# A change to a kernel

A Trainium2 kernel in raw Bass. Each change is traced through the code before it is run; then its result is given, and at the end why.

## The inputs

From the reference program:

~~~python
D_MODEL = 2048
BATCH = 1
SEQ = 256
DEPTH = 2
DEC_BATCH = 8
DEC_SEQ = 8
PAST_LEN = 256
PAGE_SIZE = 128
N_EVEN = (DEPTH + 1) // 2
N_ODD = DEPTH // 2
W_LRU = D_MODEL // 2
H_LRU = 16
BLK_LRU = W_LRU // H_LRU
CONV_LRU = 4
LRU_C = 8.0
H_ATT = 8
DV = (D_MODEL // 2) // H_ATT
DH = DV // 2
W_ATT = H_ATT * DV
W_IN_EVEN = 3 * W_ATT + 2 * W_LRU
W_OUT_EVEN = W_ATT + W_LRU
W_SC = D_MODEL
SC_CONV = 3
D_FF = 4 * D_MODEL
ROPE_THETA = 10000.0
RMS_EPS = 1e-6
Q_BLOCK = 128
NEG_INF = -1e30
kernel_name = "hybrid_rglru_diffattn_shortconv_decode_step"
~~~

The reference program's inputs, by name, type and shape:

~~~text
x_prompt: float32 [1, 256, 2048]
x_sample: float32 [8, 8, 2048]
cache_k: float32 [1, 20, 128, 8, 128]
cache_v: float32 [1, 20, 128, 8, 128]
state_lru_h: float32 [1, 8, 1024]
state_lru_conv: float32 [1, 8, 3, 1024]
state_sconv: float32 [1, 8, 2, 2048]
page_table: int32 [8, 2]
c_prompt: float32 [1, 2048]
c_sample: float32 [8, 2048]
norm_mix: float32 [2, 2048]
norm_mlp: float32 [2, 2048]
ada_mix_w: float32 [2, 2048, 6144]
ada_mix_b: float32 [2, 6144]
ada_mlp_w: float32 [2, 2048, 6144]
ada_mlp_b: float32 [2, 6144]
mlp_w1: float32 [2, 2048, 8192]
mlp_w2: float32 [2, 8192, 2048]
w_in_even: float32 [1, 2048, 5120]
w_out_even: float32 [1, 2048, 2048]
lru_conv_w: float32 [1, 4, 1024]
lru_conv_b: float32 [1, 1024]
lru_wa: float32 [1, 16, 64, 64]
lru_ba: float32 [1, 16, 64]
lru_wx: float32 [1, 16, 64, 64]
lru_bx: float32 [1, 16, 64]
lru_lam: float32 [1, 1024]
q_norm: float32 [1, 64]
k_norm: float32 [1, 64]
lambda_q1: float32 [1, 64]
lambda_k1: float32 [1, 64]
lambda_q2: float32 [1, 64]
lambda_k2: float32 [1, 64]
subln: float32 [1, 128]
w_in_odd: float32 [1, 2048, 6144]
sconv_w: float32 [1, 3, 2048]
w_out_odd: float32 [1, 2048, 2048]
~~~

## The kernel

This version passes the check below. Parts that the changes do not touch are left out, as marked.

~~~python
from contextlib import ExitStack, contextmanager
import numpy as np
import concourse.bass as bass
from concourse import mybir
F32 = mybir.dt.float32
F32R = mybir.dt.float32r
I32 = mybir.dt.int32
ALU = mybir.AluOpType
ACT = mybir.ActivationFunctionType
AX_X = mybir.AxisListType.X
P = 128
D = 2048
KT = D // P
# ... lines 14 to 16 left out
NC = 1 + NB
# ... lines 18 to 20 left out
FF = 8192
BLOCKS = FF // D
# ... lines 23 to 98 left out
    def up(self, n=1):
        self.off += n
        return self.now
@contextmanager
def looped(eng, lo, hi, per):
    if hi - lo == 1:
        yield lo
        return
    before = [(t, t.base, t.off) for t in per]
    with eng.Fori(lo, hi) as i:
        for t, base, off in before:
            t.base, t.off = base + i * per[t], off - lo * per[t]
        yield i
    for t, base, off in before:
        added = t.off - (off - lo * per[t])
        assert added == per[t], f"a turn adds {added}, not {per[t]}"
        t.base, t.off = base, off + (hi - lo) * per[t]
def trunk_kernel(nc, A, O):
    with ExitStack() as ctx:
# ... lines 118 to 130 left out
        TILE = 4 * T
# ... lines 132 to 135 left out
        RU = region(2 * KT * TILE)
        u_hi = at("u_hi", RU, [P, KT, T], F32R)
        u_lo = at("u_lo", RU + KT * TILE, [P, KT, T], F32R)
# ... lines 139 to 144 left out
        wide_later = at("wide_later", RW, [P, WIDE, D])
# ... lines 146 to 180 left out
        xtok = at("xtok", RH, [P, 3, D])
# ... lines 182 to 186 left out
        srow = at("srow", RH + 24576, [16, D])
        ytok = at("ytok", RH, [P, 3, D])
# ... lines 189 to 198 left out
        a_qn = at("a_qn", RH + 24576 + 7680, [P, 2, T])
        a_t1 = at("a_t1", RH + 24576 + 10240, [P, 2, T])
        a_t2 = at("a_t2", RH + 24576 + 12800, [P, 2, T])
        p_s = at("p_s", RM, [P, 2, 2, 384])
        p_t = at("p_t", RM + 6144, [P, 2, 384])
        s_kT = at("s_kT", RM, [P, H, PAST])
        s_q = at("s_q", RM + 8192, [P, H, 32])
        s_s = at("s_s", RM + 12800, [P, T])
        s_pt = at("s_pt", RH + 8192, [P, 3, H, 32])
        l_x2 = at("l_x2", RM, [P, 2, T])
        g_tmp = at("g_tmp", RM + 2 * TILE, [P, 2, T])
        l_a = at("l_a", RM + 4 * TILE, [P, 2, T])
        l_m = at("l_m", RM + 6 * TILE, [P, 2, T])
        l_d = at("l_d", RM + 8 * TILE, [P, 2, T])
        wgate = at("wgate", RU + 16 * TILE, [P, 2, LT, P])
        lrow = at("lrow", RM, [36, WL])
        l_g = at("l_g", RM + 4096, [P, 2, 2, T])
        l_b = at("l_b", RM + 10 * TILE, [P, 2, NB])
        srow_out = at("srow_out", RM, [18, D])
# ... lines 218 to 224 stand in the diff
            return wide_first[:, n] if n < FIRST - 2 else narrow[:, 2 * n - 2 * (FIRST - 2):2 * n - 2 * (FIRST - 2) + 2, :]
        narrow_row = narrow.rearrange("p k n -> p (k n)")
        def C(name, rows=P):
            return const[0:rows, COL[name][0]:COL[name][1]]
        def p_sum(r):
            return aux[:, 0, SEQ * r:SEQ * r + SEQ]
        def qk_tile(i):
            return 8 + i if i < 8 else i - 8
        def tok_bank(n):
            return (mm[:, 2, 0, :], aux[:, 0, :])[n % 2]
        def V(name, n=0):
            return vec[:, ROW[name] + n:ROW[name] + n + 1]
        names = set()
        def sems(text):
            out = [sem(n) for n in text.split()]
            assert not names & set(text.split())
            names.update(text.split())
            return out if len(out) > 1 else out[0]
        landed = [sem(f"landed{s}") for s in range(SLOTS)]
# ... lines 244 to 251 left out
        wide_used, narrow_used = sems("wide_used narrow_used")
# ... lines 253 to 255 left out
        vec_steps = sems("vec_steps")
# ... lines 257 to 261 left out
        ada_copied, fold_done, ada_turned, mod_ready = sems("ada_copied fold_done ada_turned mod_ready")
# ... lines 263 to 275 left out
        o_sq, o_ms, o_log, o_root, o_ready = sems("o_sq o_ms o_log o_root o_ready")
        gate_zero, gate_in = sems("gate_zero gate_in")
        l_conv, l_gates, l_tr, l_t, l_root, l_stage, l_rowT, l_row = sems("l_conv l_gates l_tr l_t l_root l_stage l_rowT l_row")
        g_poly, g_tanh = sems("g_poly g_tanh")
        y_val, y_hi = sems("y_val y_hi")
        c_copied = sem("c_copied")
        st_rowT, st_row = sems("st_rowT st_row")
        yt_t, y_even, y_odd = sems("yt_t y_even y_odd")
        stored = sems("stored")
        block = ctx.enter_context(nc.Block())
        def slab(W, row, col):
            def at_chunk(s):
                return W[row + 512 * s:row + 512 * (s + 1), bass.ds(col, COLS)].rearrange("(k p) n -> p k n", p=P)
            return at_chunk
        def ada_slab(W, k, col):
            return W[256 * k:256 * (k + 1), bass.ds(col, GCOLS)].rearrange("(k p) n -> p k n", p=P)
        def ada_burst(W, k, col):
            return W[P * k:P * (k + 4), bass.ds(col, GCOLS)].rearrange("(k p) n -> p k n", p=P)
        def ada_rows(W, row, part):
            return W[bass.ds(row, P), bass.ds(part * D, D)]
# ... lines 296 to 302 stand in the diff
        OPENING = [0, 4, 1, 5, 2, 6, 3, 7, 8, 9]
        BURSTS = [2, 2, 1, 1, 1, 1, 0, 0]
        @block.sync
        def _(sp):
            K, KW, KN = Tally(), Tally(), Tally()
            def load(src):
                slot = K.off % SLOTS
                if not (isinstance(K.now, int) and K.now < SLOTS):
                    sp.wait_ge(lo_ready, K.now - 3)
                sp.dma_start(raw[:, slot, :, :], src).then_inc(landed[slot], 16)
                K.up()
            def load_quad(src):
                for s in range(SLOTS):
                    load(src(s))
            def ada_first(n):
                slot = n % FIRST
                if n >= FIRST:
                    sp.wait_ge(first_used, n - (FIRST - 1))
                sp.dma_start(first_slot(n), ada_slab(ADA[0], n % 8, OPENING[n // 8] * GCOLS)
                             ).then_inc(first_in[slot], 16)
            def ada_wide(a, part):
                for n in range(KT):
                    slot = KW.now % WIDE
                    if KW.now >= WIDE:
                        sp.wait_ge(wide_used, KW.now - (WIDE - 1))
                    sp.dma_start(wide_later[:, slot], ada_rows(ADA[a], P * n, part)).then_inc(wide_in[slot], 16)
                    KW.up()
            def ada_narrow(a, g, tiles):
                if not (isinstance(KN.now, int) and KN.now == 0):
                    sp.wait_ge(narrow_used, KN.now)
                sp.dma_start(narrow[:, :, :], ada_burst(ADA[a], tiles[0], g * GCOLS)).then_inc(narrow_in, 16)
                KN.up()
            def turn_with_ada(src1, a, g, after):
                sources = [src1(s) for s in range(SLOTS)]
                if after is not None:
# ... lines 338 to 342 left out
            def turn_with_part(src1, a, part, row, after):
                sources = [src1(s) for s in range(SLOTS)]
                if after is not None:
                    sources += [after(s) for s in range(SLOTS)]
                for n in range(4):
                    sp.wait_ge(narrow_used, KN.now)
                    sp.dma_start(narrow_row, ada_rows(ADA[a], row + P * n, part)).then_inc(narrow_in, 16)
                    KN.up()
                    for src in sources[2 * n:2 * n + 2]:
                        load(src)
            def matrix(W, pairs, first=0):
                with looped(sp, first, pairs, {K: 4}) as j:
                    load_quad(slab(W, 0, j * COLS))
            W_IN = A["w_in_even"][0]
            def w_in_turns(first, last, a, part, after):
                with looped(sp, first, last, {K: 8, KN: 4}) as j:
                    turn_with_part(slab(W_IN, 0, j * (2 * COLS) + COLS), a, part, j * (4 * P) - first * (4 * P),
                                   slab(W_IN, 0, (j + 1) * (2 * COLS)))
                turn_with_part(slab(W_IN, 0, last * (2 * COLS) + COLS), a, part, (last - first) * (4 * P), after)
# ... lines 362 to 364 left out
                ada_first(n)
            load(opening[0])
            ada_first(15)
            for c in range(1, 4):
                load(opening[c])
            n = 16
            for c in range(32):
                for _ in range(2 * BURSTS[c % 8]):
                    ada_first(n)
                    n += 1
                load(opening[c + 4])
            sp.wait_ge(first_used, 80 - 80 % FIRST)
            turn_with_ada(slab(W_IN, 0, COLS), 0, 10, slab(W_IN, 0, 2 * COLS))
            turn_with_ada(slab(W_IN, 0, 3 * COLS), 0, 11, slab(W_IN, 0, 4 * COLS))
            w_in_turns(2, 5, 1, 0, None)
            halves = [slab(A["w_out_even"][0], 0, j * COLS) for j in range(2)]
            for s in (2, 3):
                load(halves[0](s))
            for s in (2, 3):
# ... lines 384 to 390 stand in the diff
                    load(half(s))
            matrix(A["w_out_even"][0], 8, 2)
            def mlp_weights(layer):
                return A["mlp_w1"][layer], A["mlp_w2"][layer].rearrange("(b s k p) n -> b s p k n", b=BLOCKS, s=SLOTS, p=P)
            def inward(W2, b, j):
                return lambda s: W2[bass.ds(b, 1), s, :, :, bass.ds(j * COLS, COLS)].rearrange("o p k n -> p (o k) n")
            def feed_forward(layer, b):
                W1, W2 = mlp_weights(layer)
                with looped(sp, 0, KT // 2, {K: 4}) as j:
                    load_quad(slab(W1, 0, b * D + j * COLS))
                with looped(sp, 0, KT // 2, {K: 4}) as j:
                    load_quad(inward(W2, b, j))
            def feed_with_ada(b, a, part, after):
                W1, W2 = mlp_weights(0)
                with looped(sp, 0, 3, {K: 8, KN: 4}) as j:
                    turn_with_part(slab(W1, 0, b * D + j * (2 * COLS) + COLS), a, part, j * (4 * P),
# ... lines 407 to 421 stand in the diff
                    load_quad(slab(A["w_in_odd"][0], 0, end + (part * D - COLS)))
            matrix(A["w_out_odd"][0], 8)
            with looped(sp, 0, BLOCKS, {K: 64}) as b:
                feed_forward(1, b)
        @block.gpsimd
        def _(pool):
            stores = [0]
            def store(dst, src):
                pool.dma_start(dst, src).then_inc(stored, 16)
                stores[0] += 1
            pool.dma_start(ptab[:, :], A["page_table"].rearrange("(o a) c -> o (a c)", o=1)).then_inc(tab_in, 16)
            pool.wait_ge(first_used, 80)
            pool.memset(wgate[:, :, :, :], 0.0).then_inc(gate_zero, 1)
            pool.wait_ge(gate_zero, 1)
            for n, w in enumerate((A["lru_wa"], A["lru_wx"])):
                for half in range(2):
                    pool.dma_start(wgate[64 * half:64 * half + 64, n, :, 64 * half:64 * half + 64],
                                   w[0].rearrange("(t a) i j -> a i t j", a=2)[half]).then_inc(gate_in, 16)
            for n, (kp, ks, tok) in enumerate(((O["v_p"], O["v_s"], vtok), (O["k_p"], O["k_s"], ktok))):
# ... lines 441 to 482 left out
        def _(act):
            K, G, U, AG, AF, AN = Tally(), Tally(), Tally(), Tally(), Tally(), Tally()
            N = [0]
            fn = nc.scalar.activation
            def split(n=4):
                for _ in range(n):
                    slot = K.off % SLOTS
                    act.wait_ge(landed[slot], (K.now - slot) * 4 + 16)
                    if not (isinstance(K.now, int) and K.now < SLOTS):
                        act.wait_ge(chunk_used, K.now - 3)
                    fn(w_hi[:, slot], raw[:, slot], ACT.Copy).then_inc(hi_ready, 1)
                    K.up()
            def multiplied(ahead=4):
                act.wait_ge(chunk_used, K.now - ahead)
            def ada_out(opening=False):
                if opening:
                    act.wait_ge(first_used, AF.up(8))
                else:
                    act.wait_ge(narrow_used, AN.up(4))
                if not (isinstance(AG.now, int) and AG.now == 0):
                    act.wait_ge(fold_done, AG.now)
                fn(ares[:, :], acc, ACT.Copy).then_inc(ada_copied, 1)
                AG.up()
# ... lines 506 to 509 left out
            for n in range(2):
                half = slice(D // 2 * n, D // 2 * n + D // 2)
# ... lines 512 to 570 left out
            def root():
                act.wait_ge(sq_summed, N[0] + 1)
                fn(rstd[:, :], aux[:, 0, 0:T], ACT.Ln, scale=1.0 / D, bias=C("eps")).then_inc(norm_log, 1)
# ... lines 574 to 602 left out
            def rounds(n):
                with looped(act, 0, n, {K: 4}):
                    split()
            def mlp(last):
                def hidden(r, j, ahead=4):
# ... lines 608 to 610 left out
                    fn(u_hi[:, bass.ds(j, 2), :], mtmp[:, r], ACT.Copy).then_inc(u_hi_ready, 1)
                    U.up()
                def block_(ahead):
                    with looped(act, 0, 4, {K: 8, U: 2}) as i:
                        split()
                        hidden(0, i * 4)
                        split()
                        hidden(1, i * 4 + 2)
                    rounds(7 + ahead)
                with looped(act, 0, BLOCKS - last, {K: 64, U: 8}):
                    block_(1)
                if last:
                    block_(0)
# ... lines 624 to 725 left out
            fn(small[:, 1, 12:16], small[:, 1, 12:16], ACT.Exp, scale=-0.5).then_inc(s_root, 1)
            def mixed(n):
                first = 4 * n if n < 2 else 16 + 4 * n
                fn(h_hi[:, 4 * n:4 * n + 4, :], pj[:, first:first + 4, :], ACT.Copy).then_inc(y_hi, 1)
            def squared(i):
                if i >= 2:
                    act.wait_ge(o_ms, i - 1)
                fn(l_g[:, 0, i % 2, 0:SEQ], pj[:, i, 0:SEQ], ACT.Square).then_inc(o_sq, 1)
            def rooted(i):
                act.wait_ge(o_ms, i + 1)
                if i >= 2:
                    act.wait_ge(o_ready, i - 1)
                fn(l_g[:, 1, i % 2, 0:SEQ], (mm[:, 2, 1], aux[:, 0])[i % 2][:, 0:SEQ], ACT.Ln, scale=1.0 / DV,
                   bias=C("eps")).then_inc(o_log, 1)
                act.wait_ge(o_log, i + 1)
                fn(l_g[:, 1, i % 2, 0:SEQ], l_g[:, 1, i % 2, 0:SEQ], ACT.Exp, scale=-0.5).then_inc(o_root, 1)
            act.wait_ge(stored, 64)
            act.wait_ge(y_val, 4)
            mixed(2)
# ... lines 745 to 751 stand in the diff
            for i in range(1, H):
                if i + 1 < H:
                    squared(i + 1)
                rooted(i)
                if i in (2, 4):
                    split(1)
                if i == 4:
                    act.wait_ge(s_out, 1)
                    act.wait_ge(o_ready, 4)
                    mixed(0)
            split(2)
            act.wait_ge(o_ready, H)
            mixed(1)
            split(2)
            rounds(1)
            act.wait_ge(l_rowT, 1)
            fn(lrow[:, 0:512], mm[0:36, 2, 0, :], ACT.Copy)
            fn(lrow[:, 512:1024], aux[0:36, 0, :], ACT.Copy).then_inc(l_row, 1)
            rounds(6)
# ... lines 771 to 775 left out
            G.off = 44 + 8 + 32
            with looped(act, 0, KT // 2, {K: 12, G: 3}) as j:
# ... lines 778 to 781 left out
                G.up(3)
                act.wait_ge(pair_free, G.now + 2)
                fn(u_hi[:, bass.ds(j * 2, 2), :], mtmp[:, 1], ACT.Copy).then_inc(u_hi_ready, 1)
# ... lines 785 to 801 left out
        def _(dve):
            K, G, U, steps = Tally(), Tally(), Tally(), Tally()
            G.off = 2
# ... lines 805 to 811 left out
            def split(n=4):
                for _ in range(n):
                    slot = K.off % SLOTS
                    dve.wait_ge(hi_ready, K.now + 1)
                    v.tensor_tensor(w_lo[:, slot], raw[:, slot], w_hi[:, slot].bitcast(F32), ALU.subtract
                                    ).then_inc(lo_ready, 1)
                    K.up()
# ... lines 819 to 853 left out
            AG, AT, X, R, SQ = Tally(), Tally(), Tally(), Tally(), Tally()
            X.off = 1
            def ada_bias(a, g):
                AG.up()
                dve.wait_ge(fold_done, AG.now)
                bias = vec[:, bass.ds(g * 4 + ADA_B[a], 4)].unsqueeze(2).broadcast_to([P, 4, NC])
                v.tensor_tensor(mod[:, a, bass.ds(g * 4, 4), :], folded.rearrange("p (t c) -> p t c", c=NC), bias,
                                ALU.add).then_inc(mod_ready, 1)
            def ada_part(a, part, bank, *done):
                dve.wait_ge(*done)
                dve.wait_ge(mod_ready, AG.now)
                AG.up()
                AT.up()
                v.transpose(ares[:, :], bank).then_inc(ada_turned, 1)
                dve.wait_ge(ada_turned, AT.now)
                bias = vec[:, bass.ds(part * KT + ADA_B[a], KT)].unsqueeze(2).broadcast_to([P, KT, NC])
                v.scalar_tensor_tensor(mod[:, a, bass.ds(part * KT, KT), :],
                                       ares.rearrange("p (t c) -> p t c", c=32)[:, :, 0:NC], 0.5, bias, ALU.mult, ALU.add
                                       ).then_inc(mod_ready, 1)
# ... lines 873 to 900 left out
            def norm_block(b):
                dve.wait_ge(mod_ready, 2 * b + 2)
# ... lines 903 to 1000 left out
            def gathered(p, c):
# ... lines 1002 to 1015 left out
                G.up()
# ... lines 1017 to 1035 left out
            def residual(r, j, n, ahead=4, squares=False):
                multiplied(ahead)
                dve.wait_ge(x_ready, X.now)
                gate = mod[:, n, bass.ds(j + 2 * KT, 2), 1:NC]
                step(v.tensor_tensor(gated_s[:, :, :].rearrange("p t (b q) -> p t b q", b=NB),
                                     mm[:, r, :, SEQ:T].rearrange("p t (b q) -> p t b q", b=NB),
                                     gate.unsqueeze(3).broadcast_to([P, 2, NB, DS]), ALU.mult))
                for m in range(2):
                    x = xT[:, bass.ds(j + m, 1), 0:SEQ].rearrange("p o t -> p (o t)")
                    g = mod[:, n, bass.ds(j + m + 2 * KT, 1), 0:1].rearrange("p o c -> p (o c)")
                    ins = v.scalar_tensor_tensor(x, mm[:, r, m, 0:SEQ], g, x, ALU.mult, ALU.add)
                ins.then_inc(pair_free, 1)
                settle()
                x = xT[:, bass.ds(j, 2), SEQ:T]
                v.tensor_tensor(x, x, gated_s[:, :, :], ALU.add).then_inc(x_ready, 1)
                G.up()
                X.up()
                if squares:
                    square(j, squares == "last")
            def last_pairs(n):
                split()
                residual(0, 12, n, squares=True)
                split(3)
                dve.wait_ge(mod_ready, MOD_READY[N[0]])
                amplitude()
                residual(1, 14, n, ahead=3, squares="last")
            def outward(n, squares=True, mid=None):
                per = {K: 8, G: 2, X: 2, steps: 2}
                if squares:
# ... lines 1065 to 1077 stand in the diff
                    residual(1, i * 4 + 2, n, squares=squares)
                if squares:
                    last_pairs(n)
            def turn_with_extra(out0, out1, extra=(), mid=None, late=None):
                for n in range(4):
                    split(1)
                    if n < len(extra):
                        extra[n]()
                out0()
                if mid is not None:
                    mid()
                split(3)
                if late is not None:
                    late()
                split(1)
                out1()
                for f in extra[4:]:
                    f()
            def mlp(n, last, parts=False):
                def hidden(r, j):
                    R.up()
                    dve.wait_ge(relu_out, R.now)
                    v.tensor_tensor(mtmp[:, r], mtmp[:, r], mtmp[:, r], ALU.mult).then_inc(u_val, 1)
                    U.up()
                    dve.wait_ge(u_hi_ready, U.now)
                    v.tensor_tensor(u_lo[:, bass.ds(j, 2), :], mtmp[:, r], u_hi[:, bass.ds(j, 2), :].bitcast(F32),
                                    ALU.subtract).then_inc(u_ready, 1)
                def block_(ahead, part=None, squares=False, gate=False):
                    with looped(dve, 0, 4, {K: 8, R: 2, U: 2}) as i:
                        split()
                        hidden(0, i * 4)
                        split()
                        hidden(1, i * 4 + 2)
# ... lines 1111 to 1119 stand in the diff
                            residual(0, i * 4, n)
                            split()
                            residual(1, i * 4 + 2, n)
# ... lines 1123 to 1135 stand in the diff
                    if last:
                        block_(0)
            NU = Tally()
            def project(r, j, ahead=4):
                multiplied(ahead)
                v.tensor_copy(pj[:, bass.ds(j, 2), :], mm[:, r, :, 0:T]).then_inc(pair_free, 1)
                G.up()
            def conv_and_gelu(i):
                gate = pj[:, bass.ds(i * 2 + 24, 2), :]
                def conv(k):
                    settle()
                    for m in range(2):
                        w = vec[:, bass.ds(i * 2 + (ROW["lru_conv_w"] + k * LT + m), 1)]
                        x_p = xl_p[:, bass.ds(i * 2 + m, 1), k:k + SEQ].rearrange("p o t -> p (o t)")
                        x_s = xl_s[:, bass.ds(i * 2 + m, 1), :, k:k + DS].rearrange("p o b q -> p (o b) q")
                        t_p, t_s = l_x2[:, m, 0:SEQ], l_x2[:, m, SEQ:T].rearrange("p (b q) -> p b q", b=NB)
                        if k == 0:
                            bias = vec[:, bass.ds(i * 2 + (ROW["lru_conv_b"] + m), 1)]
                            v.tensor_scalar(t_p, x_p, w, bias, ALU.mult, ALU.add)
# ... lines 1155 to 1162 left out
                def gelu(n):
                    if n == 0:
                        step(v.tensor_tensor(g_tmp[:, :, :], gate, gate, ALU.mult))
                    elif n == 1:
                        step(v.tensor_scalar(g_tmp[:, :, :], g_tmp[:, :, :], 0.044715, 1.0, ALU.mult, ALU.add))
                    elif n == 2:
                        v.tensor_tensor(g_tmp[:, :, :], g_tmp[:, :, :], gate, ALU.mult).then_inc(g_poly, 1)
                    else:
                        dve.wait_ge(g_tanh, i + 1)
                        step(v.scalar_tensor_tensor(gate, g_tmp[:, :, :], 1.0, gate, ALU.add, ALU.mult))
# ... lines 1173 to 1205 left out
            dve.wait_ge(pair_free, G.now)
# ... lines 1207 to 1215 left out
            ada_part(1, 0, acc, narrow_used, 24)
            project(1, 22, 0)
            dve.wait_ge(pair_free, G.now)
# ... lines 1219 to 1263 left out
            for h in range(H + 1):
                if h < H:
                    p_scores(h)
                if h == 0:
                    ada_part(1, 1, acc, wide_used, KT)
# ... lines 1269 to 1273 left out
            step(v.memset(s_pt[:, :, :, :], 0.0))
            settle()
            def s_keys(b):
                dve.wait_ge(s_kTt, 2 * b + 2)
                if b:
                    dve.wait_ge(s_score, b)
                v.tensor_copy(s_kT[:, 4:8, :], mm[:, 1, :, :].rearrange("p a (h k) -> p (a h) k", h=2))
                for n in range(2):
                    half = slice(DH * n, DH * n + DH)
                    for a in range(2):
                        at_col = 16 * a + 8 * n
                        ins = v.tensor_copy(s_q[half, a:H:2, at_col:at_col + DS],
                                            pj[half, a:H:2, SEQ + DS * b:SEQ + DS * b + DS])
                ins.then_inc(s_prep, 1)
            s_keys(0)
            for b in range(NB):
                dve.wait_ge(s_score, b + 1)
                step(v.tensor_scalar(s_s[:, 0:PAST], mm[:, 2, 0, 0:PAST], SCALE, None, ALU.mult))
                c0 = COL["mask_s"][0] + TS * b
                step(v.scalar_tensor_tensor(s_s[:, PAST:T], mm[:, 2, 0, PAST:T], SCALE, const[:, c0:c0 + TS],
# ... lines 1294 to 1301 stand in the diff
                step(v.tensor_tensor(small[:, 0, 11:12], small[:, 0, 10:11], lam[:, 1:2], ALU.mult))
                settle()
                v.tensor_scalar(s_s[:, :], s_s[:, :], small[:, 0, 11:12], None, ALU.mult).then_inc(s_w, 1)
                if b + 1 < NB:
                    s_keys(b + 1)
                dve.wait_ge(s_wT, b + 1)
                now, before = 8 * (b % 4), 8 * ((b - 1) % 4)
                if b:
                    dve.wait_ge(s_o, b)
                    v.memset(s_pt[:, :, :, before:before + 8], 0.0)
# ... lines 1312 to 1318 stand in the diff
                            small[:, 1, 12:16].unsqueeze(2).broadcast_to([P, 4, P]), ALU.mult).then_inc(s_norm, 1)
            def low(n, turn):
                first = 4 * n if n < 2 else 16 + 4 * n
                dve.wait_ge(y_hi, turn)
                v.tensor_tensor(h_lo[:, 4 * n:4 * n + 4, :], pj[:, first:first + 4, :],
                                h_hi[:, 4 * n:4 * n + 4, :].bitcast(F32), ALU.subtract).then_inc(h_ready, 1)
            def scaled_head(i):
                dve.wait_ge(o_root, i + 1)
                v.scalar_tensor_tensor(pj[:, i, 0:SEQ], pj[:, i, 0:SEQ], subln[:, 0:1], l_g[:, 1, i % 2, 0:SEQ],
                                       ALU.mult, ALU.mult).then_inc(o_ready, 1)
            low(2, 1)
            low(3, 2)
            split(1)
            scaled_head(0)
            split(1)
            dve.wait_ge(s_back, 1)
            for n in range(4):
                rows, cols = slice(4 * (n % 2), 4 * (n % 2) + 4), slice(SEQ + 32 * (n // 2), SEQ + 32 * (n // 2) + 32)
                ins = v.tensor_scalar(pj[:, rows, cols], mm[:, 2, 0, P * n:P * n + P].rearrange("p (j t) -> p j t", j=4),
                                      subln[:, 0:1], None, ALU.mult)
# ... lines 1339 to 1350 left out
            residual(0, 0, 0, ahead=2, squares=True)
            split()
            residual(1, 2, 0, squares=True)
            with looped(dve, 1, 3, {K: 8, G: 2, X: 2, SQ: 2, steps: 4}) as i:
                split()
                residual(0, i * 4, 0, squares=True)
                split()
                residual(1, i * 4 + 2, 0, squares=True)
# ... lines 1359 to 1364 left out
            with looped(dve, 0, KT // 2, {K: 12, G: 3, U: 1, steps: 5, Z: 1}) as j:
# ... lines 1366 to 1371 left out
                G.up(2)
                v.tensor_tensor(c_s[:, :, :, 2:2 + DS], mm[:, 1, :, SEQ:T].rearrange("p t (b q) -> p t b q", b=NB),
                                mtmp[:, 0, :, SEQ:T].rearrange("p t (b q) -> p t b q", b=NB), ALU.mult).then_inc(pair_free, 2)
                dve.wait_ge(pair_free, G.now)
# ... lines 1376 to 1396 left out
                G.up()
# ... lines 1398 to 1400 left out
                v.tensor_tensor(u_lo[:, bass.ds(j * 2, 2), :], mtmp[:, 1], u_hi[:, bass.ds(j * 2, 2), :].bitcast(F32),
                                ALU.subtract).then_inc(u_ready, 1)
            outward(2)
# ... lines 1404 to 1411 left out
        def _(pe):
            K, G, R, F, KF, KW, KN = Tally(), Tally(), Tally(), Tally(), Tally(), Tally(), Tally()
# ... lines 1414 to 1416 left out
            def pair(r, hi, lo, inputs=None, free=None, count=G, before=None, between=None):
                pe.wait_ge(*(free or (pair_free, G.now + 1)))
                for s in range(SLOTS):
                    slot = K.off % SLOTS
                    if before is not None:
                        before(s)
                    pe.wait_ge(lo_ready, K.now + 1)
                    for kk in range(4):
                        k = 4 * s + kk
                        if inputs is not None:
# ... lines 1427 to 1434 left out
                    if between is not None:
                        between(s)
                count.up()
            def pairs(n, hi, lo, inputs=None):
                if inputs is not None:
# ... lines 1440 to 1442 left out
                if n:
                    with looped(pe, 0, n // 2, {K: 8, G: 2}):
                        pair(0, hi, lo)
                        pair(1, hi, lo)
            def ada_tile_in(k, w):
                strip = slice(32 * (k % 4), 32 * (k % 4) + 32)
                return mul(acc[strip, :], cs[:, k, :], w, k < 4, k >= KT - 4)
# ... lines 1450 to 1464 left out
            def ada_wide():
                slot, k = KW.now % WIDE, KW.now % KT
                if k == 0:
                    pe.wait_ge(ada_turned, KW.now // KT + 1)
                pe.wait_ge(wide_in[slot], 16 * (KW.now // WIDE + 1))
                part_tile(acc, k, wide_later[:, slot]).then_inc(wide_used, 1)
                KW.up()
            def ada_part(bank, k):
                pe.wait_ge(narrow_in, KN.now * 16 + 16)
                part_tile(bank, k, narrow_row).then_inc(narrow_used, 1)
                KN.up()
            def ada_narrow(tiles):
                if tiles[0] == 0 and not (isinstance(F.now, int) and F.now == 0):
                    pe.wait_ge(ada_copied, F.now)
                pe.wait_ge(narrow_in, KN.now * 16 + 16)
                for k in tiles:
                    ins = ada_tile_in(k, narrow[:, k % NARROW, :])
                ins.then_inc(narrow_used, 1)
                KN.up()
            def fold():
                if not (isinstance(F.now, int) and F.now == 0):
                    pe.wait_ge(mod_ready, F.now)
# ... lines 1487 to 1491 left out
            def turn_with_part(hi, lo, bank, first, inputs=None, free=(None, None), count=G, after=None):
                def burst(first):
                    return lambda s: ada_part(bank, first + s // 2) if s % 2 == 0 else None
                pair(0, hi, lo, inputs, free[0], count, before=burst(first))
                pair(1, hi, lo, None, free[1]() if free[1] else None, count, before=burst(first + 2), between=after)
            def turn_with_ada(hi, lo, inputs=None, free=(None, None), count=G, after=None):
# ... lines 1498 to 1577 left out
            def quarter(p, c):
                slot = K.now % SLOTS
                pe.wait_ge(pair_free, G.now + 1)
# ... lines 1581 to 1594 left out
                G.up()
# ... lines 1596 to 1615 left out
            for i in range(4):
# ... lines 1617 to 1623 left out
                else:
                    if i == 2:
                        pe.wait_ge(ada_copied, F.now)
                    turn_with_part(h_hi, h_lo, acc, 4 * (i - 2), after=after)
            turn_with_part(h_hi, h_lo, acc, 8)
            turn_with_part(h_hi, h_lo, acc, 12)
            pe.wait_ge(l_tr, LT)
            pe.wait_ge(pair_free, 46)
            for i in range(17):
# ... lines 1633 to 1643 left out
                    tile = 16 + n if n < 8 else n
                    for tt in range(3):
                        rows = P if tt < 2 else TS
                        ins = turn(tok_bank(n)[0:rows, P * tt:P * tt + P], pj[:, tile, P * tt:P * tt + rows])
                    ins.then_inc(tok_t, 1)
                if i < 16:
                    ada_wide()
                if i >= 1:
                    pe.wait_ge(qk_norm, i)
                    mul(mm[:, 0, (i - 1) % 2, 0:T], C("rot"), a_qn[:, (i - 1) % 2], True, True).then_inc(qk_rot, 1)
            pe.wait_ge(qk_ready, 16)
            pe.wait_ge(tok_ready, 16)
            def p_scores(h):
                if h >= 2:
                    pe.wait_ge(p_max, h - 1)
                for n in range(2):
                    half = slice(DH * n, DH * n + DH)
                    mul(mm[:, h % 2, n, 0:P], pj[half, h, 0:P], pj[half, 8 + h, 0:P], True, True)
                    ins = mul(mm[:, h % 2, n, P:384], pj[half, h, P:SEQ], pj[half, 8 + h, 0:SEQ], True, True)
# ... lines 1663 to 1676 stand in the diff
                cols, out = slice(P * h, P * h + P), p_sum(r)
                mul(out[:, 0:P], vtok[:, 0, cols], p_t[:, r, 0:P], True, True)
                mul(out[:, P:SEQ], vtok[:, 0, cols], p_t[:, r, P:2 * P], True, False)
                mul(out[:, P:SEQ], vtok[:, 1, cols], p_t[:, r, 2 * P:384], False, True).then_inc(p_o, 1)
            p_scores(0)
            p_scores(1)
            for h in range(H):
                if h + 2 < H:
                    p_scores(h + 2)
                p_values(h)
            pe.wait_ge(p_out, H)
            def s_keys(b):
                page = (kpage, kpage2)[b % 2]
                pe.wait_ge(keys_in[b % 2], 32 * (b // 2 + 1))
                for a in range(2):
                    if b:
                        pe.wait_ge((s_kTe, s_prep)[a], b)
                    for h in range(4 * a, 4 * a + 4):
                        for g in range(PAGES):
# ... lines 1696 to 1700 left out
            for b in range(NB):
# ... lines 1702 to 1717 left out
                ada_wide()
# ... lines 1719 to 1723 left out
                ada_wide()
# ... lines 1725 to 1749 left out
            pe.wait_ge(pair_free, G.now + 2)
            half_pair(0, 2)
            head_sums(2)
            half_pair(0, 3)
            head_sums(3)
            half_pair(1, 2)
            head_sums(4, 5)
            half_pair(1, 3)
            head_sums(6, 7)
            for r in range(2):
                half_pair(r, 0)
                half_pair(r, 1)
                G.up()
            pe.wait_ge(l_stage, 1)
            for j in range(LT):
                bank = (mm[0:36, 2, 0, :], aux[0:36, 0, :])[j // 4]
                ins = turn(bank[:, P * (j % 4):P * (j % 4) + P], lstage[:, j, :])
            ins.then_inc(l_rowT, 1)
            pairs(6, h_hi, h_lo)
            def u_block():
                base, off = UB.base, UB.off
                UB.up(8)
# ... lines 1772 to 1778 stand in the diff
                        turn_with_part(h_hi, h_lo, acc, 4 * i, None,
                                       ((relu_out, R.now - 1), lambda: (relu_out, R.now - 1)), R)
# ... lines 1781 to 1787 stand in the diff
                with looped(pe, 0, BLOCKS, {K: 64, G: 8, R: 8, UB: 8}):
                    pair(0, h_hi, h_lo, h_inputs(count), (pair_free, G.now + 1), R)
                    pair(1, h_hi, h_lo, None, (pair_free, G.now + 2), R)
                    with looped(pe, 1, 4, {K: 8, R: 2}):
                        for r in range(2):
                            pair(r, h_hi, h_lo, None, (relu_out, R.now - 1), R)
                    u_inputs = u_block()
                    pair(0, u_hi, u_lo, u_inputs, (relu_out, R.now - 1))
                    pair(1, u_hi, u_lo, None, (relu_out, R.now))
                    with looped(pe, 1, 4, {K: 8, G: 2}):
                        for r in range(2):
                            pair(r, u_hi, u_lo)
            UB = Tally()
            pe.wait_ge(l_row, 1)
            norm()
            mlp_with_parts(10)
            norm()
            def three(inputs=None):
                for r in range(3):
                    pair(r, h_hi, h_lo, inputs if r == 0 else None, (pair_free, G.now))
            three(h_inputs(16))
            with looped(pe, 1, KT // 2, {K: 12, G: 3}):
                three()
            pair(0, u_hi, u_lo, lambda s, kk: pe.wait_ge(u_ready, 32 + 2 * s + 2) if kk == 0 else None)
# ... lines 1812 to 1815 left out
            pair(1, u_hi, u_lo)
            with looped(pe, 1, 4, {K: 8, G: 2}):
                pair(0, u_hi, u_lo)
                pair(1, u_hi, u_lo)
# ... lines 1820 to 1839 left out
OUTS = [("y_p", (SEQ, D), (1, SEQ, D)), ("y_s", (TS, D), (NB, DS, D)),
# ... lines 1841 to 1844 left out
        ("sc_p", (2, D), (1, 1, 2, D)), ("sc_s", (2 * NB, D), (1, NB, 2, D))]
# ... lines 1846 to 1857 left out
~~~

## The check

Each version is built for the chip and then run in the instruction-level simulator with its race detector on. The run must end, and the outputs must be finite and agree with the reference within bounds. A version can fail by a data race, a semaphore race, a deadlock, NaN or inf, wrong values, a read of memory that it has not written, or a refusal by the build. The simulator fills memory that was never written with NaN and refuses most reads of bytes that still belong to an earlier tile.

## Change 1, to the kernel above

~~~diff
--- before.py
+++ after.py
@@ -218,7 +218,7 @@
         mm = ctx.enter_context(nc.psum_tensor("mm", [P, 3, 2, 512], F32))
         aux = ctx.enter_context(nc.psum_tensor("aux", [P, 2, 512], F32))
         acc = aux[:, 1, :]
-        acc_gate = mm[:, 2, 1, :]
+        acc_gate, acc_last = mm[:, 2, 1, :], mm[:, 2, 0, :]
         folded = mm[:, 2, 1, 448:448 + 4 * NC]
         def first_slot(n):
             n %= FIRST
@@ -296,7 +296,7 @@
         ADA = [A["ada_mix_w"][0], A["ada_mlp_w"][0], A["ada_mix_w"][1], A["ada_mlp_w"][1]]
         ADA_B = [ROW["ada_mix_b"], ROW["ada_mlp_b"], ROW["ada_mix_b"] + 48, ROW["ada_mlp_b"] + 48]
         GAIN = [ROW["norm_mix"], ROW["norm_mlp"], ROW["norm_mix"] + KT, ROW["norm_mlp"] + KT]
-        MOD_READY = [8, 15, 21, 21]
+        MOD_READY = [8, 14, 21, 21]
         H_READY = [0, 10, 16, 22]
         UNITS = [(0, 1), (1, 1), (2, 2), (4, 4), (8, 4), (12, 4)]
         X_READY = [1, 9, 41, 49, 81]
@@ -384,7 +384,6 @@
                 load(halves[1](s))
             sp.wait_ge(chunk_used, 80)
             ada_wide(1, 1)
-            ada_wide(1, 2)
             ada_wide(2, 0)
             for half in halves:
                 for s in (0, 1):
@@ -407,15 +406,16 @@
                                    slab(W1, 0, b * D + (j + 1) * (2 * COLS)))
                 turn_with_part(slab(W1, 0, b * D + 7 * COLS), a, part, 12 * P, inward(W2, b, 0))
                 turn_with_part(inward(W2, b, 1), 2, 2, b * (4 * P), inward(W2, b, 2))
-                with looped(sp, 3, KT // 2, {K: 4}) as j:
+                turn_with_part(inward(W2, b, 3), 3, 2, b * (4 * P), inward(W2, b, 4))
+                with looped(sp, 5, KT // 2, {K: 4}) as j:
                     load_quad(inward(W2, b, j))
                 if after is not None:
                     load_quad(slab(W1, 0, after))
             load_quad(slab(A["mlp_w1"][0], 0, 0))
-            feed_with_ada(0, 2, 1, D)
-            with looped(sp, 1, BLOCKS - 1, {K: 64, KN: 20}) as b:
-                feed_with_ada(b, 3, b - 1, (b + 1) * D)
-            feed_with_ada(3, 3, 2, None)
+            feed_with_ada(0, 1, 2, D)
+            feed_with_ada(1, 2, 1, 2 * D)
+            feed_with_ada(2, 3, 0, 3 * D)
+            feed_with_ada(3, 3, 1, None)
             with looped(sp, 1, KT // 2 + 1, {K: 12}) as j:
                 end = sp.snap(j * COLS)
                 for part in (1, 2, 0):
@@ -745,7 +745,7 @@
             squared(0)
             mixed(3)
             squared(1)
-            act.wait_ge(wide_used, KT * 3)
+            act.wait_ge(wide_used, KT * 2)
             split(1)
             rooted(0)
             split(1)
@@ -1065,13 +1065,14 @@
                     step(v.memset(sq_sum[:, :, :], 0.0))
                     settle()
                     per |= {SQ: 2, steps: 4}
+                with looped(dve, 0, 2, per) as i:
+                    split()
+                    residual(0, i * 4, n, squares=squares)
+                    split()
+                    residual(1, i * 4 + 2, n, squares=squares)
                 if mid is not None:
-                    split()
-                    residual(0, 0, n, squares=squares)
-                    split()
-                    residual(1, 2, n, squares=squares)
                     mid()
-                with looped(dve, 0 if mid is None else 1, 3 if squares else 4, per) as i:
+                with looped(dve, 2, 3 if squares else 4, per) as i:
                     split()
                     residual(0, i * 4, n, squares=squares)
                     split()
@@ -1111,9 +1112,9 @@
                     if part is not None:
                         NU.up(16)
                         ada_part(*part, acc, narrow_used, NU.now)
-                        NU.up(4)
+                        NU.up(8)
                     if ahead:
-                        outward(n, squares, (lambda: ada_part(2, 2, acc_gate, narrow_used, NU.now)) if gate else None)
+                        outward(n, squares, last_parts if gate else None)
                     else:
                         with looped(dve, 0, 3, {K: 8, G: 2, X: 2, steps: 2}) as i:
                             split()
@@ -1123,13 +1124,16 @@
                         split()
                         residual(0, 12, n)
                         residual(1, 14, n, ahead=0)
+                def last_parts():
+                    ada_part(2, 2, acc_gate, narrow_used, NU.now - 4)
+                    ada_part(3, 2, acc_last, narrow_used, NU.now)
                 per = {G: 8, R: 8, U: 8, X: 8, steps: 8}
                 if parts:
                     NU.up(24)
+                    block_(1, (1, 2))
                     block_(1, (2, 1))
-                    with looped(dve, 1, BLOCKS - 1, {K: 64, AG: 1, AT: 1, NU: 20, **per}) as b:
-                        block_(1, (3, b - 1))
-                    block_(1, (3, 2), squares=True, gate=True)
+                    block_(1, (3, 0))
+                    block_(1, (3, 1), squares=True, gate=True)
                 else:
                     with looped(dve, 0, BLOCKS - last, {K: 64, **per}):
                         block_(1)
@@ -1294,8 +1298,6 @@
                                             ALU.mult, ALU.add))
                 settle()
                 v.tensor_reduce(small[:, 0, 8:9], s_s[:, :], AX_X, ALU.max, negate=True).then_inc(s_max, 1)
-                if b == 0:
-                    ada_part(1, 2, acc, wide_used, 2 * KT)
                 dve.wait_ge(s_exp, b + 1)
                 step(v.reciprocal(small[:, 0, 10:11], small[:, 0, 9:10]))
                 settle()
@@ -1312,7 +1314,7 @@
                 v.tensor_copy(s_pt[:, 0:2, :, now:now + 8], mm[:, 2, 0, 0:P].rearrange("p (a h q) -> p a h q", a=2, h=H))
                 v.tensor_copy(s_pt[0:TS, 2, :, now:now + 8], mm[0:TS, 2, 0, P:P + 64].rearrange("p (h q) -> p h q", h=H)
                               ).then_inc(s_pte, 1)
-            ada_part(2, 0, acc, wide_used, 3 * KT)
+            ada_part(2, 0, acc, wide_used, 2 * KT)
             dve.wait_ge(s_root, 1)
             v.tensor_tensor(s_kT[:, 2:4, :].rearrange("p a (n d) -> p (a n) d", n=2),
                             aux[:, 0, :].rearrange("p (n d) -> p n d", n=4),
@@ -1663,14 +1665,12 @@
                 ins.then_inc(p_score, 1)
             def p_values(h):
                 r = h % 2
-                ada_wide()
                 pe.wait_ge(p_w, h + 1)
                 if h >= 2:
                     pe.wait_ge(p_pt, h - 1)
                 for k in range(3):
                     ins = turn(mm[:, 2, r, P * k:P * k + P], p_s[:, r, 0, P * k:P * k + P])
                 ins.then_inc(p_wT, 1)
-                ada_wide()
                 pe.wait_ge(p_pt, h + 1)
                 if h >= 1:
                     pe.wait_ge(p_out, h)
@@ -1772,7 +1772,7 @@
                 return lambda s, kk: pe.wait_ge(u_ready, base + (off + 2 * s + 2)) if kk == 0 else None
             def mlp_with_parts(count):
                 for b in range(BLOCKS):
-                    pe.wait_ge(ada_turned, b + 4)
+                    pe.wait_ge(ada_turned, b + 3)
                     turn_with_part(h_hi, h_lo, acc, 0, h_inputs(count),
                                    ((pair_free, G.now + 1), lambda: (pair_free, G.now + 2)), R)
                     for i in range(1, 4):
@@ -1781,7 +1781,8 @@
                     relu = R.now
                     turn_with_part(u_hi, u_lo, acc_gate, 4 * b, u_block(),
                                    ((relu_out, relu - 1), lambda: (relu_out, relu)))
-                    with looped(pe, 1, 4, {K: 8, G: 2}):
+                    turn_with_part(u_hi, u_lo, acc_last, 4 * b, None, (None, None))
+                    with looped(pe, 2, 4, {K: 8, G: 2}):
                         for r in range(2):
                             pair(r, u_hi, u_lo)
             def mlp(count):
~~~

### Trace

1. The hunks, in order.
- `acc_last = mm[:, 2, 0, :]`: a new name for a PSUM bank, beside `acc_gate = mm[:, 2, 1, :]`.
- `MOD_READY[1]`: 15 becomes 14.
- sync: `ada_wide(1, 2)` goes; the wide rows drop from 48 to 32.
- sync `feed_with_ada`: a further `turn_with_part` for (3, 2); the feeds become (1,2), (2,1), (3,0), (3,1), unrolled.
- scalar: `wide_used` wait, 48 to 32.
- vector `outward`: two turns, then `mid()`, then the rest.
- vector `block_`: `NU.up(8)`, `last_parts`, new part order.
- vector: `ada_part(1, 2, acc, wide_used, 2 * KT)` at b == 0 is removed; (2, 0) waits for 32.
- PE: two `ada_wide()` leave `p_values`; `ada_turned` wait is b + 3; a turn into `acc_last` is added.

2. Wide counts. PE takes 16 in the `range(17)` loop (`if i < 16`), then two in each of NB = 8 decode turns: 32. Sync issues 2 × 16 = 32. `ada_wide` tests k == 0 at KW = 0 and 16, waiting for `ada_turned` 1 and 2. Part (1, 0) gives 1 and (1, 1) gives 2, the latter at h == 0 after `wide_used` 16. Part (2, 0) waits for 32. The counts agree and no cycle is seen.

3. `ada_turned` in the MLP. After (2, 0) the count is 3, and block 0 waits for 0 + 3. Block 0's (1, 2) makes 4, for b = 1; then 5 and 6 for b = 2 and 3. Each overwrite of `acc` therefore follows the transpose that read it.

4. Narrow counts. Each block has 16 bursts into `acc`, 4 into `acc_gate` and 4 into `acc_last`, 24 in all. Vector starts at NU = 24. In block 0 it waits for 40, then reaches 48. In the last block it starts at 96, waits for 112, then reaches 120. `last_parts` waits for 116 for (2, 2) and 120 for (3, 2). PE's order is 96+16 = 112, gate to 116, last to 120. These match.

5. Could `mid()` after four output pairs deadlock? PE carries the `acc_last` bursts in output pairs 2 and 3. Vector's two turns run `split` four times and call residual for pairs 0 to 3, the last of which needs output pair 3 finished. Sync issues the (3, 2) bursts with `inward` 3 and 4, one pair ahead of PE. All 120 uses can be reached. Sync loads 1–2, 3–4, then 5, 6, 7 and the next block's first: the same chunks as before.

6. Is `acc_last` free? `mm[:, 2, 0]` was last read in `lrow[:, 0:512]`, and PE waits `l_row` 1 before the MLP. MLP pairs use r = 0 and 1, and the norm reads `aux[:, 0]`. The bank keeps its partial sums across blocks, as `acc_gate` does. Bank mm[2,1] is transposed while mm[2,0] is idle. `three()` rewrites r = 2 only after the norm that follows `last_parts`. The Trainium skill's PSUM page keys collisions by bank and quadrant; none shows here.

7. `mod_ready` totals. Twelve groups come first, then (1,0)=13, (1,1)=14, (2,0)=15, (1,2)=16, (2,1)=17, (3,0)=18, (3,1)=19, (2,2)=20, (3,2)=21. The MLP norm needs parts 0 and 1 of a = 1, so 14 suffices. The next norm waits for 21, after `last_parts`. Both constants hold.

8. Who reads part 2 of a = 1? `residual` does: `gate = mod[:, n, bass.ds(j + 2 * KT, 2), 1:NC]`, n = 1, read first in block 0 at j = 0. Formerly it was written in decode turn 0, and the following `ada_part` waited `mod_ready` for it. Now the writer is `block_(1, (1, 2))`, directly before `outward`. The write comes first in program order, so the bytes are not unwritten.

9. Is that write complete before the read? `ada_part` ends with `v.scalar_tensor_tensor(mod[...])...then_inc(mod_ready, 1)` and does not wait for this increment. In block 0 `squares` is False, so `outward` has neither the memset nor its `settle()`. Next come `split()` and `residual(0, 0, 1)`.
- `split` waits `hi_ready` for output round 1.
- `residual` runs `multiplied(4)`, then waits `x_ready` at X.now, then multiplies with `gate`.

No printed wait here names `mod_ready` 16. The body of vector's `multiplied` is left out; by the scalar one of the same name it waits `chunk_used` at K.now - ahead.

10. Does one of those waits carry the order indirectly? Vector is one round ahead: in the last trip of the hidden loop the second `split()` covers output round 0, and `hidden(1, 14)` follows, both before `ada_part`. After round 1 is split, K.now - 4 ends at round 0. PE's round 0 needs `lo_ready` of round 0, `u_ready` and `narrow_in`, all from work earlier than `ada_part`. `hi_ready` of round 1 needs `landed`, for which sync waits `lo_ready` of round 0, and `chunk_used` of round 0. `x_ready` dates from the preceding residuals. None of these chains passes through an instruction at or after the `mod` write. The first later use of `mod_ready` is the next `ada_part`, in block 1.

11. Does the queue itself order it? The Trainium skill's VectorE page says the DRAIN does not make a same-engine read-after-write safe and that a semaphore is needed. It also reports that one intervening op removes the staleness on silicon, and four subtractions stand between here. That is timing, not an ordering by wait. The kernel spends `step`/`settle` or a named wait on each such printed dependence, for example `ada_turned` between transpose and use, and `x_ready` before each residual. Here that pairing is missing for `mod[:, 1, 32:48]`.

12. The other new parts: (2,1), (3,0) and (3,1) are each followed by an `ada_part` waiting on `mod_ready`. (2,2) is followed by (3,2), and `last_pairs` waits for 21. Only (1,2) is consumed unguarded.

13. Weighing: counts, banks and slots close. The unordered write and read of `mod` on vector in MLP block 0 is there on every schedule. Values would probably be right, so the detector is the likely place of failure. The forecast is a data race, with the doubt that intervening instructions or the unseen `multiplied` cover it.

Verdict before the run: it fails with a data race (chance of passing: 25 in 100).

### Result

The version failed with a data race.

~~~text
RaceCondition: Single-core race (core 0)
READ(mod_62) without proper synchronization with prior op WRITE(mod_62) which is DVE instruction #802, but this READ is only synchronized with DVE instructions through #801.
Prior Instruction I-5317 : DVE TensorScalarPtr wait:S[ada_turned]>=4 out=[dt.float32@mod_62_set+720:[[1728, 128], [1, 144]]] in=[dt.float32@ares_84_set:[[512, 128], [32, 16], [1, 9]], 0.5, dt.float32@vec_61_set+192:[[371, 128], [1, 16], [0, 9]]] op0=AluOpType.mult reverse0=False op1=AluOpType.add reverse1=False apply_transpose=False is_tensor_scalar_addr=False is_scalar_tensor_tensor=True is_tensor_tensor_scan=False negate_second_output=False  update:S[mod_ready]++1
Current Instruction I-5349 : DVE TensorTensor out=[dt.float32@gated_s_65_set:[[128, 128], [1, 128]]] in=[dt.float32@mm_set+256:[[3072, 128], [512, 2], [1, 64]], dt.float32@mod_62_set:R[DVE_tmp_5360][[1728, 128], [9, 2], [1, 8], [0, 8]]] op=AluOpType.mult  update:S[vec_steps]++1
Prior Instruction Traceback:
  File 
~~~

## Trying a fix

Step 9 found this fault: DVE #802 (I-5317) is the `mod[:, 1, 32:48]` write of part (1, 2), and I-5349 is the `gate` multiply. A wait for `mod_ready` 16, which is `AG.now` after that part, is missing; `block_` can supply it before `outward`.

~~~diff
--- before.py
+++ after.py
@@ -1113,4 +1113,5 @@
                         NU.up(16)
                         ada_part(*part, acc, narrow_used, NU.now)
+                        dve.wait_ge(mod_ready, AG.now)
                         NU.up(8)
                     if ahead:
~~~

`AG.now` counts the `mod_ready` increments, so block 0 waits for 16 and the later blocks for 17, 18 and 19. Each count is reached by vector instructions already issued, so no cycle arises. The wait orders both readers of `gate` in `residual`. No count or bank changes. The remaining risk is a fault in the new `acc_last` turns or the moved parts that this race hid; the counts of steps 4 and 7 speak against one. Chance of passing: 88 in 100.

The patched version passed the check.

The pass confirms that the missing order was the fault; the patched version was not run on a chip. The patch cures it and keeps every moved part. In blocks 1 to 3 its waits for 17, 18 and 19 are more order than these parts need: the next `ada_part` or `last_pairs` waits before their bytes are read. The forecast's "both readers of `gate`" is inexact: one instruction in `residual` reads `gate`, and the two that follow read the same part through `g`; the wait orders all three.

## Why change 1 failed

The deciding rule comes from the message: program order on DVE does not count as synchronization, so a read needs a wait that carries the write's completion, directly or through other instructions, or an explicit drain between the two. Before the change, part (1, 2) was written at `b == 0`, and `ada_part(2, 0, ...)` waited for `mod_ready` 15, its completion then, long before `residual`.

On a chip, harm is unlikely. The Trainium skill's VectorE page says DRAIN does not protect a same-engine read-after-write, but measured that one intervening DVE op removes the staleness.

The trace in hindsight. The forecast was right. Steps 8, 9 and 10 decided it, and they hold. Step 9 rested on vector's left-out `multiplied`; the message settles that doubt, since it finds no synchronization with the write. Step 11 rightly refused to take the four subtractions for an order. Its view that the values would probably be right was not tested in the failing run, which ended at the race. The patched version, with only the wait added, bears out the closures of counts, banks and deadlock in steps 2 to 7 for the simulator.

To carry over. When a change moves a producer next to its consumer on VectorE, check that a wait that carries the producer's completion, directly or through other instructions, or an explicit drain stands between them; an earlier placement may have had it from a later call's wait.
